# Reordering the Pool-accumulated modulation units, with the second shift reduced inside the attention phase

A Trainium2 kernel in raw Bass, reviewed for correctness before it was run.

## The reference

~~~python
import math
import jax, jax.numpy as jnp
from jax import lax
import numpy as np
D_MODEL = 2048
BATCH = 1
SEQ = 256
DEPTH = 1
CHUNK = 64
EPS = 1e-6
ATTN_WIDTH = D_MODEL // 2
HEAD_DIM = 64
N_Q_HEADS = ATTN_WIDTH // HEAD_DIM
N_KV_HEADS = max(1, N_Q_HEADS // 8)
Q_PER_KV = N_Q_HEADS // N_KV_HEADS
WINDOW = 128
WINDOW_CHUNKS = max(1, WINDOW // CHUNK)
KEY_BLOCK = WINDOW_CHUNKS * CHUNK
RET_WIDTH = D_MODEL - ATTN_WIDTH
RET_HEAD_DIM = 256
N_RET_HEADS = RET_WIDTH // RET_HEAD_DIM
D_FF = 4 * D_MODEL
KV_WIDTH = N_KV_HEADS * HEAD_DIM
IN_COLS = ATTN_WIDTH + 2 * KV_WIDTH + 4 * RET_WIDTH
N_MOD = 6
kernel_name = "hybrid_swa_sink_retention_block"
def _alibi_slopes(n_heads):
    return np.array([2.0 ** (-8.0 * (h + 1) / n_heads) for h in range(n_heads)], dtype=np.float32)
def _retention_log_gammas(n_heads):
    return np.log(1.0 - 2.0 ** (-5.0 - np.arange(n_heads, dtype=np.float64))).astype(np.float32)
def rmsnorm(x, g):
    xf = x.astype(jnp.float32)
    y = xf * lax.rsqrt(jnp.mean(xf * xf, axis=-1, keepdims=True) + EPS)
    return (y * g.astype(jnp.float32)).astype(x.dtype)
def modulate(h, shift, scale):
    return h * (1.0 + scale[:, None, :]) + shift[:, None, :]
def _band(t, n_chunks):
    parts = []
    for w in range(WINDOW_CHUNKS - 1, -1, -1):
        shifted = jnp.pad(t, ((0, 0), (w, 0), (0, 0), (0, 0), (0, 0)))[:, :n_chunks]
        parts.append(shifted)
    return jnp.concatenate(parts, axis=2)
def sliding_window_attention(q, k, v, sinks):
    b, t = q.shape[0], q.shape[1]
    n_chunks = t // CHUNK
    qc = q.reshape(b, n_chunks, CHUNK, N_KV_HEADS, Q_PER_KV, HEAD_DIM)
    kb = _band(k.reshape(b, n_chunks, CHUNK, N_KV_HEADS, HEAD_DIM), n_chunks)
    vb = _band(v.reshape(b, n_chunks, CHUNK, N_KV_HEADS, HEAD_DIM), n_chunks)
    scores = jnp.einsum('bcqhgd,bckhd->bchgqk', qc, kb).astype(jnp.float32) * (HEAD_DIM ** -0.5)
    q_pos = (WINDOW_CHUNKS - 1) * CHUNK + np.arange(CHUNK)
    k_pos = np.arange(KEY_BLOCK)
    dist = jnp.asarray(np.abs(q_pos[:, None] - k_pos[None, :]).astype(np.float32))
    slopes = jnp.asarray(_alibi_slopes(N_Q_HEADS)).reshape(N_KV_HEADS, Q_PER_KV)
    scores = scores - slopes[:, :, None, None] * dist
    key_chunk = jnp.arange(n_chunks)[:, None] - (WINDOW_CHUNKS - 1) + jnp.asarray(k_pos // CHUNK)[None, :]
    valid = (key_chunk >= 0)[None, :, None, None, None, :]
    scores = jnp.where(valid, scores, jnp.float32(-1e30))
    s = sinks.astype(jnp.float32).reshape(N_KV_HEADS, Q_PER_KV)[None, None, :, :, None, None]
    m = jnp.maximum(jnp.max(scores, axis=-1, keepdims=True), s)
    p = jnp.exp(scores - m)
    probs = p / (jnp.sum(p, axis=-1, keepdims=True) + jnp.exp(s - m))
    out = jnp.einsum('bchgqk,bckhd->bcqhgd', probs.astype(v.dtype), vb)
    return out.reshape(b, t, N_Q_HEADS * HEAD_DIM)
def retention(q, k, v):
    b, t = q.shape[0], q.shape[1]
    n_chunks = t // CHUNK
    f32 = jnp.float32
    def to_chunks(a):
        return a.astype(f32).reshape(b, n_chunks, CHUNK, N_RET_HEADS, RET_HEAD_DIM).transpose(1, 0, 3, 2, 4)
    qc, kc, vc = to_chunks(q), to_chunks(k) * (RET_HEAD_DIM ** -0.5), to_chunks(v)
    log_g = jnp.asarray(_retention_log_gammas(N_RET_HEADS))
    idx = jnp.arange(CHUNK, dtype=f32)
    intra_decay = jnp.exp(log_g[:, None, None] * jnp.abs(idx[:, None] - idx[None, :]))
    cross_decay = jnp.exp(log_g[:, None] * (idx + 1.0))
    state_decay = jnp.exp(log_g[:, None] * (CHUNK - 1.0 - idx))
    chunk_decay = jnp.exp(log_g * CHUNK)
    def step(state, xs):
        qi, ki, vi = xs
        a = jnp.einsum('bhqd,bhkd->bhqk', qi, ki) * intra_decay[None]
        o = jnp.einsum('bhqk,bhkv->bhqv', a, vi)
        o = o + jnp.einsum('bhqd,bhdv->bhqv', qi, state) * cross_decay[None, :, :, None]
        state = state * chunk_decay[None, :, None, None] + jnp.einsum(
            'bhkd,bhkv->bhdv', ki * state_decay[None, :, :, None], vi)
        return state, o
    s0 = jnp.zeros((b, N_RET_HEADS, RET_HEAD_DIM, RET_HEAD_DIM), f32)
    _, outs = lax.scan(step, s0, (qc, kc, vc))
    return outs.transpose(1, 0, 3, 2, 4).reshape(b, t, N_RET_HEADS, RET_HEAD_DIM)
def head_group_norm(y, g):
    mu = jnp.mean(y, axis=-1, keepdims=True)
    var = jnp.mean(jnp.square(y - mu), axis=-1, keepdims=True)
    yn = (y - mu) * lax.rsqrt(var + EPS)
    return yn.reshape(y.shape[0], y.shape[1], -1) * g.astype(jnp.float32)
def setup_inputs(seed: int = 0) -> dict:
    key = jax.random.key(seed)
    ks = jax.random.split(key, 16)
    f32 = jnp.float32
    nrm = lambda k, shape, s: jax.random.normal(k, shape, f32) * s
    return {
        "x": nrm(ks[0], (BATCH, SEQ, D_MODEL), 1.0),
        "c": nrm(ks[1], (BATCH, D_MODEL), 1.0),
        "w_ada": nrm(ks[2], (DEPTH, D_MODEL, N_MOD * D_MODEL), 0.5 * D_MODEL ** -0.5),
        "b_ada": nrm(ks[3], (DEPTH, N_MOD * D_MODEL), 0.01),
        "g_mix": 1.0 + nrm(ks[4], (DEPTH, D_MODEL), 0.02),
        "w_in": nrm(ks[5], (DEPTH, D_MODEL, IN_COLS), D_MODEL ** -0.5),
        "beta_attn": 1.0 + nrm(ks[6], (DEPTH, ATTN_WIDTH), 0.02),
        "sinks": nrm(ks[7], (DEPTH, N_Q_HEADS), 1.0),
        "g_ret": 1.0 + nrm(ks[8], (DEPTH, RET_WIDTH), 0.02),
        "w_out": nrm(ks[9], (DEPTH, D_MODEL, D_MODEL), D_MODEL ** -0.5),
        "g_ffn": 1.0 + nrm(ks[10], (DEPTH, D_MODEL), 0.02),
        "w1": nrm(ks[11], (DEPTH, D_MODEL, D_FF), D_MODEL ** -0.5),
        "w2": nrm(ks[12], (DEPTH, D_FF, D_MODEL), D_FF ** -0.5),
        "g_final": 1.0 + nrm(ks[13], (D_MODEL,), 0.02),
    }
def reference(x, c, w_ada, b_ada, g_mix, w_in, beta_attn, sinks, g_ret, w_out, g_ffn, w1, w2, g_final):
    b, t, _ = x.shape
    for layer in range(DEPTH):
        mod = c @ w_ada[layer] + b_ada[layer]
        sh1, sc1, gt1, sh2, sc2, gt2 = jnp.split(mod, N_MOD, axis=-1)
        h = modulate(rmsnorm(x, g_mix[layer]), sh1, sc1)
        proj = h @ w_in[layer]
        cuts = np.cumsum([ATTN_WIDTH, KV_WIDTH, KV_WIDTH, RET_WIDTH, RET_WIDTH, RET_WIDTH])
        qa, ka, va, qr, kr, vr, gr = jnp.split(proj, cuts, axis=-1)
        ya = sliding_window_attention(
            qa.reshape(b, t, N_Q_HEADS, HEAD_DIM),
            ka.reshape(b, t, N_KV_HEADS, HEAD_DIM),
            va.reshape(b, t, N_KV_HEADS, HEAD_DIM),
            sinks[layer]) * beta_attn[layer]
        yr = retention(qr.reshape(b, t, N_RET_HEADS, RET_HEAD_DIM),
                       kr.reshape(b, t, N_RET_HEADS, RET_HEAD_DIM),
                       vr.reshape(b, t, N_RET_HEADS, RET_HEAD_DIM))
        yr = (jax.nn.silu(gr.astype(jnp.float32)) * head_group_norm(yr, g_ret[layer])).astype(x.dtype)
        y = jnp.concatenate([ya.astype(x.dtype), yr], axis=-1) @ w_out[layer]
        x = x + gt1[:, None, :] * y
        h2 = modulate(rmsnorm(x, g_ffn[layer]), sh2, sc2)
        f = jnp.square(jax.nn.relu(h2 @ w1[layer])) @ w2[layer]
        x = x + gt2[:, None, :] * f
    return rmsnorm(x, g_final)
_drawn_inputs = setup_inputs
def setup_inputs(seed=0):
    import zlib
    import numpy as np
    out = dict(_drawn_inputs(seed))
    spreads = {}
    factors = {'b_ada': 2.878,
     'g_mix': 5.408,
     'beta_attn': 25.723,
     'sinks': 8.0,
     'g_ret': 38.336,
     'g_ffn': 18.901,
     'g_final': 7.88}
    for name, (base, spread) in spreads.items():
        noise = np.random.default_rng([zlib.crc32(name.encode()), seed]).standard_normal(out[name].shape)
        drawn = base * np.exp(spread * noise) if base else spread * noise
        out[name] = __import__('jax').numpy.asarray(drawn.astype(out[name].dtype))
    for name, factor in factors.items():
        out[name] = (out[name] * factor).astype(out[name].dtype)
    return out
~~~

## The kernel before

This version passed the check below.

Parts that the change does not touch are left out, as marked.

~~~python
from contextlib import ExitStack
import numpy as np
import concourse.bass as bass
from concourse import mybir
F32 = mybir.dt.float32
F32R = mybir.dt.float32r
ACT = mybir.ActivationFunctionType
ALU = mybir.AluOpType
AX_X = mybir.AxisListType.X
P = 128
D = 2048
T = 256
TT = T // P
KT = D // P
CHUNK = 64
HEAD = 64
KV_COLS = 128
ATTN = D // 2
RET_HEAD = 256
RET_HEADS = (D - ATTN) // RET_HEAD
PAIRS = ATTN // P
FF = 4 * D
EPS = 1e-6
IN_COLS = ATTN + 2 * KV_COLS + 4 * (D - ATTN)
G = 2048
STAGES = 4
FEAT_COLS = 256
TOK_COLS = 512
STRIPS = D // TOK_COLS
# ... lines 30 to 35 left out
HALF = KT // 2
# ... lines 37 to 42 left out
JOBS = w_in_jobs(0, []) + w_in_jobs(HALF, [("tok", VR0 + TOK_COLS, 0, KT)])
JOBS += [("out_attn", TOK_COLS * n, 0, HALF) for n in range(STRIPS)]
JOBS += [("out_ret", TOK_COLS * n, HALF, HALF) for n in range(STRIPS)]
J_B = len(w_in_jobs(0, []))
J_BQ, J_BV1, J_BQKR, J_BGR, J_BVR = J_B + 1, J_B + 5, J_B + 6, J_B + 14, J_B + 16
J_OA = J_BVR + 1
J_OR = J_OA + STRIPS
J_MLP = J_OR + STRIPS
N_GROUPS = [nk // (8 if kind == "feat" else 4) for kind, _, _, nk in JOBS]
FIRST = [sum(N_GROUPS[:j]) for j in range(len(JOBS) + 1)]
LAST_GROUP = [f - 1 for f in FIRST[1:]]
G_B, G_OA = FIRST[J_B], FIRST[J_OA]
SILU_AT = [G_OA - 2, G_OA - 1, G_OA, G_OA + 1, G_OA + 2, G_OA + 5]
SUPER = FF // D
G_MLP = FIRST[J_MLP]
F_JOBS = D // FEAT_COLS
B_GROUPS = 2 * F_JOBS
T_GROUPS = 4
SH1, SC1, GT1, SH2, SC2, GT2 = (n * D for n in range(6))
POOL_UNITS = [(GT1, 0), (SH2, 1), (SC2, 1), (GT2, 0)]
PRE = 2 * KT
ITEMS = [("tile", n) for n in range(KT)]
for _g in range(FIRST[J_MLP]):
    while sum(i[0] == "tile" for i in ITEMS) < KT + min(KT, 1 + _g * 6 // 7):
        ITEMS.append(("tile", sum(i[0] == "tile" for i in ITEMS)))
    ITEMS.append(("group", _g))
ITEM_OF_GROUP = [i for i, item in enumerate(ITEMS) if item[0] == "group"]
ITEM_OF_TILE = [i for i, item in enumerate(ITEMS) if item[0] == "tile"]
ADA_5, ADA_3 = 35, 47
ADA_START = 16
ADA_BEFORE_MLP = 3 * KT + 2
VEC_PIECES = [(0, 0), (0, 1), (0, 2), (0, 3), (1, 0), (1, 1)]
POOL_PIECES = [(1, 2), (1, 3)]
V_MIX, V_FFN, V_BETA, V_GRET, V_C = 0, 16, 32, 40, 48
def key_count(t):
    return P * (t + 1)
def build(nc, x, c, w_ada, b_ada, g_mix, w_in, beta_attn, sinks, g_ret, w_out, g_ffn, w1, w2,
          g_final, consts, decay_in, out):
    with ExitStack() as ctx:
        base = 16512
# ... lines 83 to 89 left out
        def sem(name):
            return ctx.enter_context(nc.semaphore(name))
# ... lines 92 to 147 left out
        ps_job = ctx.enter_context(nc.psum_tensor("ps_job", [P, 4, 512], F32))
        ps = ctx.enter_context(nc.psum_tensor("ps", [P, 4, 512], F32))
# ... lines 150 to 234 left out
        def _(sp):
            def load_group(src, slot, read):
                if not isinstance(read, int) or read > 0:
                    sp.wait_ge(lo_ready, read)
                sp.dma_start(stage[:, slot, :].rearrange("p (k n) -> p k n", k=src.shape[1]), src).then_inc(stage_full[slot], 16)
            def ada_source(m):
                return w_ada[0, (m % KT) * P:(m % KT + 1) * P, POOL_UNITS[m // KT][0]:POOL_UNITS[m // KT][0] + D]
            def load_tile(m):
                if ada_prev(m) >= 0:
                    sp.wait_ge(ada_used, ada_prev(m) + 1)
                sp.dma_start(ada_slots[ada_slot(m)], ada_source(m)).then_inc(ada_full[ada_slot(m)], 16)
            sources = [group_source(j, q) for j in range(J_MLP) for q in range(N_GROUPS[j])]
            for i, (what, n) in enumerate(ITEMS):
# ... lines 248 to 250 left out
                else:
                    src = sources[n]
                    for m in ada_loads[n]:
                        if m == 3:
                            sp.wait_ge(turned, 8)
                        if m == 4:
                            sp.wait_ge(act_ready, 4)
                        load_tile(m)
                        if m == ADA_5 + 2:
                            sp.wait_ge(ada_used, ADA_5)
                            sp.dma_start(x_sb[:, :, :], x_v).then_inc(x_reloaded, 16)
                load_group(src, i % STAGES, i - STAGES + 1)
                if (what, n) == ("group", G_OA + 3):
                    sp.wait_ge(pv_done, PAIRS)
                    sp.dma_start(decay[:, :, :], decay_in.rearrange("h p n -> p h n")).then_inc(decay_loaded, 16)
            def w1_groups(row, g0):
                for u in range(4):
# ... lines 268 to 270 left out
            def w1_block(s, g0, m0=0):
                with sp.Fori(m0, F_JOBS // 2) as m:
                    w1_groups(s * D + m * (2 * FEAT_COLS), g0 + m * 4)
            def w2_block(s, g0, with_ada):
                def job(n, n_static):
                    if with_ada:
                        m = ADA_BEFORE_MLP + 2 + n_static
                        sp.wait_ge(ada_used, s * 4 + (m - 1))
                        rows = w_ada_v[:, bass.ds(s * 4 + (m % KT), 1), GT2:GT2 + D].rearrange("p a n -> p (a n)")
                        sp.dma_start(ada_slots[ada_slot(m)], rows).then_inc(ada_full[ada_slot(m)], 16)
                    for q in range(T_GROUPS):
                        src = w2_v[:, bass.ds(s * KT + 4 * q, 4), bass.ds(n * TOK_COLS, TOK_COLS)]
# ... lines 283 to 287 left out
                else:
                    with sp.Fori(0, STRIPS) as n:
                        job(n, None)
            w1_groups(0, G_MLP)
            load_tile(ADA_BEFORE_MLP)
            load_tile(ADA_BEFORE_MLP + 1)
            w1_block(0, G_MLP, 1)
            with sp.Fori(0, SUPER - 1) as s:
                w2_block(s, G_MLP + 16 + s * 32, True)
                w1_block(s + 1, G_MLP + 32 + s * 32)
            w2_block(SUPER - 1, G_MLP + 16 + (SUPER - 1) * 32, False)
            sp.wait_ge(mod_ready, 4)
            sp.dma_start(acc[:, 1, :], g_final.rearrange("(a n) -> a n", a=1).to_broadcast([P, D])).then_inc(gfin_loaded, 16)
            def store(t, n):
                sp.dma_start(out_v[:, t, n * TOK_COLS:(n + 1) * TOK_COLS], x_sb[:, t, n * TOK_COLS:(n + 1) * TOK_COLS]).then_inc(out_stored, 16)
            for i, (t, n) in enumerate(VEC_PIECES):
                sp.wait_ge(out_ready, i + 1)
                store(t, n)
                if i % 3 == 2:
                    sp.wait_ge(pool_out, i // 3 + 1)
                    store(*POOL_PIECES[i // 3])
            sp.wait_ge(out_stored, 16 * TT * STRIPS)
        @block.gpsimd
        def _(pool):
            zeroed, biased = 0, [0, 0]
            def load_bias(dst, col, a):
                pool.dma_start(dst, b_ada[0:1, col:col + dst.shape[1]]).then_inc(bias_loaded[a], 16)
                biased[a] += 1
            def zero(a):
                nonlocal zeroed
                nc.gpsimd.memset(acc[:, a, :], 0.0).then_inc(acc_zeroed, 1)
                zeroed += 1
                pool.wait_ge(acc_zeroed, zeroed)
            for a in range(2):
                zero(a)
                load_bias(acc[0:1, a, 0:D // 2], SH1 + a * (D // 2), a)
                load_bias(acc[0:1, a, D // 2:D], SC1 + a * (D // 2), a)
            nc.gpsimd.memset(ones[:, :], 1.0).then_inc(ones_set, 1)
            for u, (col, a) in enumerate(POOL_UNITS):
                if col == GT2:
                    pool.wait_ge(gate_spread, STRIPS)
                elif col == GT1:
                    pool.wait_ge(mod_summed, 1)
                elif col == SH2:
                    pool.wait_ge(mod_summed, 2)
                else:
                    pool.wait_ge(mod_summed, 3)
                zero(a)
                load_bias(acc[0:1, a, :], col, a)
                pool.wait_ge(bias_loaded[a], 16 * biased[a])
                for k in range(KT):
                    n = u * KT + k
                    pool.wait_ge(ada_scaled, n + 1)
                    nc.gpsimd.tensor_tensor(acc[:, a, :], ada_slots[ada_slot(n)], acc[:, a, :], ALU.add).then_inc(ada_used, 1)
                    pool.wait_ge(ada_used, n + 1)
                    if n == 3 * KT + 3:
                        pool.wait_ge(squares, 2 + 2 * STRIPS)
                        nc.gpsimd.memset(f_acc[:, :, :], 0.0).then_inc(f_zeroed, 1)
            pool.wait_ge(gfin_loaded, 16)
            for i, (t, n) in enumerate(POOL_PIECES):
                cols = slice(n * TOK_COLS, (n + 1) * TOK_COLS)
                pool.wait_ge(act_scaled, i + 1)
                nc.gpsimd.tensor_tensor(x_sb[:, t, cols], x_sb[:, t, cols], acc[:, 1, cols], ALU.mult).then_inc(pool_out, 1)
        @block.scalar
        def _(act):
            act.dma_start(vec_rows[V_MIX:V_MIX + KT, :], g_mix.rearrange("a (k p) -> (a k) p", p=P)).then_inc(vec_loaded, 16)
            act.dma_start(vec_rows[V_FFN:V_FFN + KT, :], g_ffn.rearrange("a (k p) -> (a k) p", p=P)).then_inc(vec_loaded, 16)
            act.dma_start(vec_rows[V_BETA:V_BETA + 8, :], beta_attn.rearrange("a (k p) -> (a k) p", p=P)).then_inc(vec_loaded, 16)
            act.dma_start(vec_rows[V_GRET:V_GRET + 8, :], g_ret.rearrange("a (k p) -> (a k) p", p=P)).then_inc(vec_loaded, 16)
            act.dma_start(vec_rows[V_C:V_C + KT, :], c.rearrange("a (k p) -> (a k) p", p=P)).then_inc(vec_loaded, 16)
            act.dma_start(cst[:, :], consts).then_inc(cst_loaded, 16)
            act.dma_start(x_sb[:, :, :], x_v).then_inc(x_loaded, 16)
            act.dma_start(sink_row, sinks.to_broadcast([P, 16])).then_inc(sinks_loaded, 16)
            act.wait_ge(x_loaded, 16)
            for t in range(TT):
                nc.scalar.activation(act_hl[:, 4 * t:4 * t + 4, :], x_sb[:, t, :].rearrange("p (k n) -> p k n", k=4), ACT.Square,
                                     accum_out=sq_sum[:, t:t + 1]).then_inc(squares, 1)
            def root(dst, src, n):
# ... lines 366 to 388 left out
            def copy_gate(n, spread):
                act.wait_ge(gate_spread, spread)
                if spread > 1:
                    act.wait_ge(x_updated, spread - 1)
# ... lines 393 to 432 left out
            def retention_head(h):
                act.wait_ge(ret_turned, h + 1)
                if h == 0:
                    act.wait_ge(group_used, G_OA)
                for e in range(2):
                    k = 2 * h + e
                    nc.scalar.activation(act_hl[:, PAIRS + k, 0:T], ps[:, h, e * T:(e + 1) * T], ACT.Copy,
                                         scale=vec_T[:, V_GRET + k:V_GRET + k + 1]).then_inc(ret_hi, 1)
            for j in range(J_MLP):
                for q in range(N_GROUPS[j]):
# ... lines 443 to 459 left out
                    if g in (LAST_GROUP[J_BGR] + 3, LAST_GROUP[J_BGR + 1] + 3):
# ... lines 461 to 463 left out
                        if n == 0:
                            act.wait_ge(scores_done, PAIRS)
                        nc.scalar.activation(gate_sig[:, :, cols], gate[:, :, cols], ACT.Exp, scale=-1.0).then_inc(gate_exp, 1)
                    if g == G_OA + 4:
                        root(gn_std, gn_var, 2)
# ... lines 469 to 480 left out
            static_group(G_MLP + 1)
            act.wait_ge(mod_ready, 4)
            for k in range(KT):
                if k % 2 == 0:
                    act.wait_ge(turned, 8 + k // 2 + 1)
                nc.scalar.activation(h2_T[:, k, :], ps[:, (k // 2) % 4, (k % 2) * T:(k % 2 + 1) * T], ACT.Identity,
                                     bias=shift2[:, k:k + 1], scale=scale2[:, k:k + 1]).then_inc(h_ready, 1)
            def fills(g0, u):
                return (PRE + g0 + u) // STAGES + 1
# ... lines 490 to 498 left out
            PB = J_MLP % 2
# ... lines 500 to 550 left out
            for t, n in POOL_PIECES:
                cols = slice(n * TOK_COLS, (n + 1) * TOK_COLS)
                nc.scalar.activation(x_sb[:, t, cols], x_sb[:, t, cols], ACT.Copy, scale=rstd[:, t:t + 1]).then_inc(act_scaled, 1)
        @block.tensor
        def _(pe):
            pe.wait_ge(vec_loaded, 80)
            pe.wait_ge(cst_loaded, 16)
            nc.tensor.transpose(ps[:, 0, 0:64], vec_rows[:, :], ident[0:64, 0:64]).then_inc(vec_turned, 1)
            def turn_normed(first):
                for r in range(8):
# ... lines 561 to 573 left out
            turn_normed(True)
            def sum_mod(a, bank, col):
                for k in range(KT):
                    last = nc.tensor.matmul(ps[:, bank, col + k:col + k + 1], acc[:, a, k * P:(k + 1) * P], ones[:, 0:1], start=True, stop=True)
                last.then_inc(mod_summed, 1)
            pe.wait_ge(ones_set, 1)
            pe.wait_ge(turned_out, 8)
# ... lines 581 to 601 left out
            def token_group(src, k0, ring, pair, first_group, last_group):
                for k in range(4):
                    for t in range(TT):
# ... lines 605 to 608 left out
                        wl = w_lo[:, ring, k * TOK_COLS:(k + 1) * TOK_COLS]
                        nc.tensor.matmul(o, a_hi, wh, start=first_group and k == 0, stop=False)
                        nc.tensor.matmul(o, a_hi, wl, start=False, stop=False)
                        last = nc.tensor.matmul(o, a_lo, wh, start=False, stop=last_group and k == 3)
                last.then_inc(group_used, 1)
            def spread_kv():
                pe.wait_ge(evacuated, J_B + 1)
                for e in range(2):
                    for half in range(2):
                        last = nc.tensor.matmul(ps[half * 64:half * 64 + 64, 0, e * T:(e + 1) * T], ident[:, e * 64:e * 64 + 64],
                                                tmp[:, 0, :], start=True, stop=True, skip_group_check=True)
                last.then_inc(kv_spread, 1)
                for t in range(TT):
                    last = nc.tensor.transpose(ps[:, 1, t * P:(t + 1) * P], tmp[:, 1, t * P:(t + 1) * P], ident)
                last.then_inc(kv_spread, 1)
            def scores(b):
                pe.wait_ge(evacuated, J_BQ + b // 2 + 1)
                if b:
                    pe.wait_ge(logits_ready, b)
                if b == 0:
                    pe.wait_ge(scaled_keys, 1)
                    pe.wait_ge(kv_ready, 1)
                for t in range(TT):
                    nk = key_count(t)
                    for e in range(2):
                        last = nc.tensor.matmul(ps[:, e, P * t:P * t + nk], q_T[64 * e:64 * e + 64, b, t * P:(t + 1) * P],
                                                k_dup[64 * e:64 * e + 64, b // 4, 0:nk], start=True, stop=True)
                last.then_inc(scores_done, 1)
            def turn_probs(b):
                pe.wait_ge(probs_ready, b + 1)
                if b:
                    pe.wait_ge(att_ready, b)
                for e in range(2):
                    for m in range(2):
                        s = slice(256 + e * 256 + m * P, 256 + e * 256 + (m + 1) * P)
                        nc.tensor.transpose(ps[:, 2, e * 256 + m * P:e * 256 + (m + 1) * P], probs[b % 2][:, s], ident)
                for e in range(2):
                    last = nc.tensor.transpose(ps[:, 3, e * P:(e + 1) * P], probs[b % 2][:, e * P:(e + 1) * P], ident)
                last.then_inc(probs_turned, 1)
            def probs_values(b):
                pe.wait_ge(probs_T_ready, 2 * b + 2)
                kv = slice(64 * (b // 4), 64 * (b // 4) + 64)
                for e in range(2):
                    o = ps[64 * e:64 * e + 64, 3, 256:512]
                    nc.tensor.matmul(o[:, 0:P], v_att[:, 0, kv], probs_T[:, e * P:(e + 1) * P], start=True, stop=True)
                    for m in range(2):
                        s = slice(256 + e * 256 + m * P, 256 + e * 256 + (m + 1) * P)
                        last = nc.tensor.matmul(o[:, P:2 * P], v_att[:, m, kv], probs_T[:, s], start=(m == 0), stop=(m == 1))
                last.then_inc(pv_done, 1)
            def ret_qk(h):
                for m in range(2):
                    for e in range(2):
                        o = ps[:, h, 0:T] if m == 0 else ps[:, h, T:T + P]
                        last = nc.tensor.matmul(o, qk_ret[:, PAIRS + 2 * h + e, m * P:(m + 1) * P],
                                                qk_ret[:, 2 * h + e, m * P:T], start=(e == 0), stop=(e == 1))
                last.then_inc(qk_done, 1)
            def ret_values(h):
                v0, v1 = (v_ret[:, h // 2, t, (h % 2) * RET_HEAD:(h % 2 + 1) * RET_HEAD] for t in range(TT))
                nc.tensor.matmul(ps[:, h, 0:256], decay[:, h, 0:P], v0, start=True, stop=True)
                nc.tensor.matmul(ps[:, h, 256:512], decay[:, h, P:2 * P], v0, start=True, stop=False)
                nc.tensor.matmul(ps[:, h, 256:512], decay[:, h, 2 * P:3 * P], v1, start=False, stop=True).then_inc(ret_done, 1)
            def turn_ret(h):
                pe.wait_ge(ret_normed, h + 1)
                for e in range(2):
                    for t in range(TT):
                        last = nc.tensor.transpose(ps[:, h, e * T + t * P:e * T + (t + 1) * P],
                                                   gate[:, t, (2 * h + e) * P:(2 * h + e + 1) * P], ident)
                last.then_inc(ret_turned, 1)
            def spread_gate(n, bank):
                nc.tensor.matmul(ps[:, bank, :], ones[:, :], acc[:, 0, n * 512:(n + 1) * 512], start=True, stop=True).then_inc(gate_spread, 1)
            for j in range(J_MLP):
                kind, _, k0, _ = JOBS[j]
                for q in range(N_GROUPS[j]):
                    g = FIRST[j] + q
                    pe.wait_ge(lo_ready, ITEM_OF_GROUP[g] + 1)
                    if q == 0 and jobs_out_before(j):
                        pe.wait_ge(evacuated, jobs_out_before(j))
                    if g == 0:
                        pe.wait_ge(act_ready, 2)
                    if g == G_B:
                        pe.wait_ge(act_ready, 4)
                    if g == G_OA:
                        pe.wait_ge(att_ready, PAIRS // 2)
                    if g == G_OA + 1:
                        pe.wait_ge(att_ready, PAIRS)
                    if j == J_OR:
# ... lines 695 to 699 left out
                    if g == G_B - 2:
                        pe.wait_ge(lo_ready, ITEM_OF_TILE[2 * KT - 1] + 1)
                        sum_mod(1, 2, 0)
                    if g == G_B + 1:
                        spread_kv()
                    if pair_at(g, 6) is not None:
                        probs_values(pair_at(g, 6))
                    if pair_at(g, 5) is not None:
                        turn_probs(pair_at(g, 5))
                    if pair_at(g, 1) is not None:
                        scores(pair_at(g, 1))
                    if g == G_OA:
                        pe.wait_ge(att_ready, PAIRS)
                        pe.wait_ge(ada_used, 2 * KT)
                        sum_mod(1, 3, 384)
                        for h in range(RET_HEADS):
                            if h == 3:
                                pe.wait_ge(mod_ready, 3)
                            ret_qk(h)
                    if g == G_OA + 1:
                        pe.wait_ge(qk_decayed, RET_HEADS)
                        pe.wait_ge(evacuated, J_OA)
                        for h in range(RET_HEADS):
                            ret_values(h)
                    if g in (G_OA + 4, G_OA + 5):
                        turn_ret(2 * (g - G_OA - 4))
                        turn_ret(2 * (g - G_OA - 4) + 1)
                    if j >= J_OR - 1 and j < J_MLP - 1 and q == 1:
                        n = j + 1 - J_OR
                        if n == 0:
                            pe.wait_ge(ret_ready, 2 * RET_HEADS)
                            pe.wait_ge(ada_used, KT)
                        if n >= 2:
                            pe.wait_ge(gate_copied, n - 1)
                        spread_gate(n, n % 2)
                    if j == J_MLP - 1 and q == 0:
                        pe.wait_ge(ada_used, 3 * KT)
                        sum_mod(1, 3, 0)
            pe.wait_ge(mod_ready, 4)
            pe.wait_ge(normed, 2)
            turn_normed(False)
            PB = J_MLP % 2
            def w1_two(g, j, first):
                for jj in range(2):
                    for q in range(2):
                        u = 2 * jj + q
                        pe.wait_ge(lo_ready, PRE + 1 + u + g)
                        if q == 0:
                            pe.wait_ge(evacuated, j - 1 + jj)
                        if first and jj == 0:
                            pe.wait_ge(act_ready, 4 + 2 * (q + 1))
                        feature_group(8 * q, u % 2, (PB + jj) % 2, q == 1)
            def w1_block(g0, j0, first):
                if first:
                    w1_two(g0, j0, True)
                    with pe.Fori(1, F_JOBS // 2) as m:
                        w1_two(g0 + m * 4, j0 + m * 2, False)
# ... lines 757 to 759 left out
            def w2_block(g0, j0, blocks_done, last):
                for jj in range(STRIPS):
                    for q in range(T_GROUPS):
# ... lines 763 to 770 left out
                        if last and q == 0:
                            if jj == 0:
                                pe.wait_ge(ada_used, 4 * KT)
                            if jj >= 2:
                                pe.wait_ge(gate_copied, STRIPS + jj - 1)
# ... lines 776 to 782 left out
        def _(dve):
# ... lines 784 to 791 left out
            def sum_tile(n):
# ... lines 793 to 798 left out
                nc.vector.scalar_tensor_tensor(out=acc[:, a, :], in0=stage[:, item % STAGES, :], scalar=vec_T[:, V_C + k:V_C + k + 1],
                                               in1=acc[:, a, :], op0=ALU.mult, op1=ALU.add).then_inc(lo_ready, 1)
            def row_norm(total, roots):
                nc.vector.tensor_scalar(mean_sq, total, 1.0 / D, EPS, ALU.mult, ALU.add).then_inc(var_ready, 1)
                dve.wait_ge(std_ready, roots)
                link(nc.vector.reciprocal(rstd, std))
# ... lines 805 to 829 left out
            def take_modulation(half):
                bank, k = 2 * half, 8 * half
                dve.wait_ge(mod_summed, half + 1)
                link(nc.vector.tensor_copy(shift1[:, k:k + 8], ps[:, bank, 0:8]))
                nc.vector.scalar_tensor_tensor(out=scale1[:, k:k + 8], in0=ps[:, bank, 8:16], scalar=1.0, in1=vec_T[:, V_MIX + k:V_MIX + k + 8],
                                               op0=ALU.add, op1=ALU.mult).then_inc(mod_ready, 1)
                dve.wait_ge(mod_ready, half + 1)
            take_modulation(0)
            dve.wait_ge(turned_out, 8)
            def modulate(q):
                for k in range(4 * q, 4 * q + 4):
                    nc.vector.tensor_scalar(xn_T[:, k, :], xn_T[:, k, :], scale1[:, k:k + 1], shift1[:, k:k + 1],
                                            ALU.mult, ALU.add).then_inc(h_ready, 1)
            def modulated_tail(source, q, hi):
                dve.wait_ge(mod_hi, hi)
# ... lines 845 to 850 left out
                nc.vector.tensor_tensor(w_lo[:, ring, :], stage[:, slot, :], w_hi[:, ring, :].bitcast(F32), ALU.subtract).then_inc(lo_ready, 1)
            modulate(0)
            modulate(1)
            sum_tile(KT)
            modulated_tail(xn_T, 0, 1)
            modulated_tail(xn_T, 1, 2)
            split_group(0, ITEM_OF_GROUP[0] % STAGES, 0, 1)
            def sum_cross(dst, pair, crossed):
                dve.wait_ge(cross_copied, crossed)
                nc.vector.tensor_tensor(dst, ps_job[:, 2 * pair:2 * pair + 2, 0:T], tmp[:, :, :], ALU.add).then_inc(evacuated, 1)
            def logits(b):
                dve.wait_ge(scores_done, b + 1)
                for t in range(TT):
                    nk, at = key_count(t), 256 * t
                    for e in range(2):
                        h = 2 * b + e
                        slope = 2.0 ** (-8.0 * (h + 1) / (2 * PAIRS))
                        last = nc.vector.scalar_tensor_tensor(out=probs[b % 2][:, at + e * nk:at + (e + 1) * nk], in0=dist[:, P * t:P * t + nk],
                                                              scalar=float(np.float32(slope)), in1=ps[:, e, P * t:P * t + nk],
                                                              op0=ALU.mult, op1=ALU.add)
                        if (t, e) != (TT - 1, 1):
                            steps[0] += 1
                            last.then_inc(vec_step, 1)
                link(last)
                for t in range(TT):
# ... lines 876 to 880 left out
                link(last)
                link(nc.vector.scalar_tensor_tensor(out=nmax, in0=mx, scalar=-1.0, in1=nsink4[:, 4 * b:4 * b + 4], op0=ALU.mult, op1=ALU.min))
                nc.vector.tensor_tensor(d_sink, sink4[:, 4 * b:4 * b + 4], nmax, ALU.add).then_inc(logits_ready, 1)
            def normalise(b):
# ... lines 885 to 897 left out
            def attention_tail(b):
                dve.wait_ge(att_hi, b + 1)
                nc.vector.scalar_tensor_tensor(out=act_hl[:, b, T:2 * T], in0=ps[:, 3, 256:512], scalar=vec_T[:, V_BETA + b:V_BETA + b + 1],
                                               in1=act_hl[:, b, 0:T].bitcast(F32), op0=ALU.mult, op1=ALU.subtract).then_inc(att_ready, 1)
            def silu_gate(step):
                n, part = step // 3, step % 3
# ... lines 904 to 924 left out
            def group_norm(h):
# ... lines 926 to 929 left out
                for t in range(TT):
# ... lines 931 to 933 left out
                    nc.vector.scalar_tensor_tensor(out=s, in0=ps[:, h, t * 256:(t + 1) * 256], scalar=bn2[:, 2 * i:2 * i + 1],
                                                   in1=s, op0=ALU.subtract, op1=ALU.mult).then_inc(vec_step, 1)
                dve.wait_ge(vec_step, steps[0])
                for t in range(TT):
# ... lines 938 to 944 left out
            def retention_tail(h):
                dve.wait_ge(ret_hi, 2 * h + 2)
                for e in range(2):
                    k = 2 * h + e
                    nc.vector.scalar_tensor_tensor(out=act_hl[:, PAIRS + k, T:2 * T], in0=ps[:, h, e * T:(e + 1) * T],
                                                   scalar=vec_T[:, V_GRET + k:V_GRET + k + 1], in1=act_hl[:, PAIRS + k, 0:T].bitcast(F32),
                                                   op0=ALU.mult, op1=ALU.subtract).then_inc(ret_ready, 1)
            def gated_strip(part, n, spread):
                s = slice(n * 512, (n + 1) * 512)
# ... lines 954 to 963 left out
            def add_residual(part, n, j, pair, used):
# ... lines 965 to 967 left out
                steps[0] += 1
                nc.vector.tensor_tensor(part[:, 0, s], ps_job[:, 2 * pair, :], gate_n, ALU.mult).then_inc(vec_step, 1)
                nc.vector.tensor_tensor(part[:, 1, s], ps_job[:, 2 * pair + 1, :], gate_n, ALU.mult).then_inc(evacuated, 1)
                dve.wait_ge(vec_step, steps[0])
                dve.wait_ge(evacuated, j + 1)
                nc.vector.tensor_tensor(x_sb[:, :, s], x_sb[:, :, s], part[:, :, s], ALU.add).then_inc(x_updated, 1)
            def take_out(j):
                kind, c0, k0, nk = JOBS[j]
# ... lines 976 to 989 left out
            for j in range(J_MLP):
                for q in range(N_GROUPS[j]):
# ... lines 992 to 1013 left out
                        dve.wait_ge(kv_spread, 2)
                        nc.vector.tensor_copy(v_att[:, :, :], ps[:, 1, 0:256].rearrange("p (t n) -> p t n", t=2)).then_inc(kv_ready, 1)
                    if pair_at(g, 3) is not None:
                        logits(pair_at(g, 3))
                    if g == G_OA + 2:
                        dve.wait_ge(decay_loaded, 16)
                        for h in range(RET_HEADS):
                            dve.wait_ge(qk_done, h + 1)
                            nc.vector.tensor_tensor(decay[:, h, :], ps[:, h, 0:384], decay[:, h, :], ALU.mult).then_inc(qk_decayed, 1)
                    for step, at in enumerate(SILU_AT):
                        if g == at:
                            silu_gate(step)
                    if g == G_OA + 1:
                        dve.wait_ge(mod_summed, 3)
                        nc.vector.tensor_copy(shift2, ps[:, 3, 384:384 + KT]).then_inc(mod_ready, 1)
                    if g == G_OA + 3:
                        group_stats()
                    if g in (G_OA + 4, G_OA + 5):
                        group_norm(2 * (g - G_OA - 4))
                        group_norm(2 * (g - G_OA - 4) + 1)
                    if g in (G_OA + 6, G_OA + 7):
                        retention_tail(2 * (g - G_OA - 6))
                        retention_tail(2 * (g - G_OA - 6) + 1)
                    if j >= J_OR and q == 1:
                        gated_strip(y_part, j - J_OR, j - J_OR + 1)
            split_group(G_MLP, G_MLP % STAGES, 0, G_MLP + 1)
            take_out(J_MLP - 1)
            dve.wait_ge(mod_summed, 4)
            nc.vector.scalar_tensor_tensor(out=scale2, in0=ps[:, 3, 0:KT], scalar=1.0, in1=vec_T[:, V_FFN:V_FFN + KT],
                                           op0=ALU.add, op1=ALU.mult).then_inc(mod_ready, 1)
            dve.wait_ge(squares, 2 + 2 * STRIPS)
            link(nc.vector.tensor_reduce(bn2[:, 0:2], sq_sum.rearrange("p (t n) -> p t n", t=TT), AX_X, ALU.add))
# ... lines 1046 to 1053 left out
            PB = J_MLP % 2
            def hidden(n, crossed, j_done, pair):
                sum_cross(tmp[:, :, :], pair, crossed)
                dve.wait_ge(evacuated, j_done)
                nc.vector.scalar_tensor_tensor(out=tmp[:, :, :], in0=tmp[:, :, :], scalar=0.0, in1=tmp[:, :, :],
                                               op0=ALU.max, op1=ALU.mult).then_inc(hid_f32, 1)
            def hidden_tail(n, k0):
                dve.wait_ge(hid_hi, n + 1)
                nc.vector.tensor_tensor(hid_hl[:, bass.ds(k0, 2), T:2 * T], tmp[:, :, :], hid_hl[:, bass.ds(k0, 2), 0:T].bitcast(F32),
                                        ALU.subtract).then_inc(hid_ready, 1)
            N_FEAT = 0
# ... lines 1065 to 1109 left out
            with dve.Fori(0, SUPER - 1) as s:
                w2_block(G_MLP + 16 + s * 32, J_MLP + 8 + s * 12, 7 + s * 8, False)
                w1_first(8 + s * 8, G_MLP + 32 + s * 32, J_MLP + 12 + s * 12, True)
                w1_rest(8 + s * 8, G_MLP + 32 + s * 32, J_MLP + 12 + s * 12)
            gl, jl = G_MLP + 16 + 32 * (SUPER - 1), J_MLP + 8 + 12 * (SUPER - 1)
            w2_block(gl, jl, 8 * SUPER - 1, True)
            add_residual(f_acc, STRIPS - 1, jl + 3, (PB + 3) % 2, gl + 16)
            dve.wait_ge(squares, 2 + 4 * STRIPS)
            link(nc.vector.tensor_reduce(bn2[:, 0:2], sq_sum.rearrange("p (t n) -> p t n", t=TT), AX_X, ALU.add))
            row_norm(bn2[:, 0:2], 4).then_inc(normed, 1)
            dve.wait_ge(normed, 3)
            dve.wait_ge(gfin_loaded, 16)
            for t, n in VEC_PIECES:
                cols = slice(n * TOK_COLS, (n + 1) * TOK_COLS)
                nc.vector.scalar_tensor_tensor(out=x_sb[:, t, cols], in0=x_sb[:, t, cols], scalar=rstd[:, t:t + 1],
                                               in1=acc[:, 1, cols], op0=ALU.mult, op1=ALU.mult).then_inc(out_ready, 1)
_INS = ["x", "c", "w_ada", "b_ada", "g_mix", "w_in", "beta_attn", "sinks", "g_ret", "w_out", "g_ffn", "w1", "w2", "g_final"]
def shape_constants():
    tok = np.arange(T)
    consts = np.zeros((P, P + 384), np.float32)
    consts[:, 0:P] = np.eye(P)
    for t in range(TT):
        q = tok[t * P:(t + 1) * P, None]
        k = tok[None, 0:P * (t + 1)]
        behind = q // CHUNK - k // CHUNK
        keep = (behind >= 0) & (behind <= 1)
        consts[:, P + P * t:P + P * t + P * (t + 1)] = np.where(keep, -np.abs(q - k), -1e34)
    log_g = np.log(1.0 - 2.0 ** (-5.0 - np.arange(RET_HEADS, dtype=np.float64)))
# ... lines 1138 to 1144 left out
def kernel(**inputs):
# ... lines 1146 to 1150 left out
    args = [nc.dram_tensor(n, a.shape, mybir.dt.from_np(a.dtype), kind="ExternalInput").ap() for n, a in arrays.items()]
    out = nc.dram_tensor("out_y", (1, T, D), F32, kind="ExternalOutput").ap()
# ... lines 1153 to 1156 left out
~~~

## The change

The second shift (SH2) becomes the first unit the Pool engine accumulates, ahead of the first gate. Its column sums are then ready during attention and no longer hold the PE at the start of the output projection. Shifts and scales now use accumulator half 0 and gates use half 1, so each half is refilled as soon as its last reader is done. The SH2 reduction goes into spare columns of a score bank at pair 5, and DVE copies it out with that pair's logits. The final gain vector moves to half 0.

~~~diff
--- before.py
+++ after.py
@@ -51,16 +51,17 @@
 N_GROUPS = [nk // (8 if kind == "feat" else 4) for kind, _, _, nk in JOBS]
 FIRST = [sum(N_GROUPS[:j]) for j in range(len(JOBS) + 1)]
 LAST_GROUP = [f - 1 for f in FIRST[1:]]
 G_B, G_OA = FIRST[J_B], FIRST[J_OA]
+SH2_PAIR = 5
 SILU_AT = [G_OA - 2, G_OA - 1, G_OA, G_OA + 1, G_OA + 2, G_OA + 5]
 SUPER = FF // D
 G_MLP = FIRST[J_MLP]
 F_JOBS = D // FEAT_COLS
 B_GROUPS = 2 * F_JOBS
 T_GROUPS = 4
 SH1, SC1, GT1, SH2, SC2, GT2 = (n * D for n in range(6))
-POOL_UNITS = [(GT1, 0), (SH2, 1), (SC2, 1), (GT2, 0)]
+POOL_UNITS = [(SH2, 0), (GT1, 1), (SC2, 0), (GT2, 1)]
 PRE = 2 * KT
 ITEMS = [("tile", n) for n in range(KT)]
 for _g in range(FIRST[J_MLP]):
     while sum(i[0] == "tile" for i in ITEMS) < KT + min(KT, 1 + _g * 6 // 7):
@@ -296,9 +297,9 @@
                 w2_block(s, G_MLP + 16 + s * 32, True)
                 w1_block(s + 1, G_MLP + 32 + s * 32)
             w2_block(SUPER - 1, G_MLP + 16 + (SUPER - 1) * 32, False)
             sp.wait_ge(mod_ready, 4)
-            sp.dma_start(acc[:, 1, :], g_final.rearrange("(a n) -> a n", a=1).to_broadcast([P, D])).then_inc(gfin_loaded, 16)
+            sp.dma_start(acc[:, 0, :], g_final.rearrange("(a n) -> a n", a=1).to_broadcast([P, D])).then_inc(gfin_loaded, 16)
             def store(t, n):
                 sp.dma_start(out_v[:, t, n * TOK_COLS:(n + 1) * TOK_COLS], x_sb[:, t, n * TOK_COLS:(n + 1) * TOK_COLS]).then_inc(out_stored, 16)
             for i, (t, n) in enumerate(VEC_PIECES):
                 sp.wait_ge(out_ready, i + 1)
@@ -325,14 +326,10 @@
             nc.gpsimd.memset(ones[:, :], 1.0).then_inc(ones_set, 1)
             for u, (col, a) in enumerate(POOL_UNITS):
                 if col == GT2:
                     pool.wait_ge(gate_spread, STRIPS)
-                elif col == GT1:
-                    pool.wait_ge(mod_summed, 1)
-                elif col == SH2:
-                    pool.wait_ge(mod_summed, 2)
                 else:
-                    pool.wait_ge(mod_summed, 3)
+                    pool.wait_ge(mod_summed, u + 1)
                 zero(a)
                 load_bias(acc[0:1, a, :], col, a)
                 pool.wait_ge(bias_loaded[a], 16 * biased[a])
                 for k in range(KT):
@@ -346,9 +343,9 @@
             pool.wait_ge(gfin_loaded, 16)
             for i, (t, n) in enumerate(POOL_PIECES):
                 cols = slice(n * TOK_COLS, (n + 1) * TOK_COLS)
                 pool.wait_ge(act_scaled, i + 1)
-                nc.gpsimd.tensor_tensor(x_sb[:, t, cols], x_sb[:, t, cols], acc[:, 1, cols], ALU.mult).then_inc(pool_out, 1)
+                nc.gpsimd.tensor_tensor(x_sb[:, t, cols], x_sb[:, t, cols], acc[:, 0, cols], ALU.mult).then_inc(pool_out, 1)
         @block.scalar
         def _(act):
             act.dma_start(vec_rows[V_MIX:V_MIX + KT, :], g_mix.rearrange("a (k p) -> (a k) p", p=P)).then_inc(vec_loaded, 16)
             act.dma_start(vec_rows[V_FFN:V_FFN + KT, :], g_ffn.rearrange("a (k p) -> (a k) p", p=P)).then_inc(vec_loaded, 16)
@@ -624,8 +621,11 @@
             def scores(b):
                 pe.wait_ge(evacuated, J_BQ + b // 2 + 1)
                 if b:
                     pe.wait_ge(logits_ready, b)
+                if b == SH2_PAIR:
+                    pe.wait_ge(ada_used, KT)
+                    sum_mod(0, 0, 384)
                 if b == 0:
                     pe.wait_ge(scaled_keys, 1)
                     pe.wait_ge(kv_ready, 1)
                 for t in range(TT):
@@ -674,9 +674,9 @@
                         last = nc.tensor.transpose(ps[:, h, e * T + t * P:e * T + (t + 1) * P],
                                                    gate[:, t, (2 * h + e) * P:(2 * h + e + 1) * P], ident)
                 last.then_inc(ret_turned, 1)
             def spread_gate(n, bank):
-                nc.tensor.matmul(ps[:, bank, :], ones[:, :], acc[:, 0, n * 512:(n + 1) * 512], start=True, stop=True).then_inc(gate_spread, 1)
+                nc.tensor.matmul(ps[:, bank, :], ones[:, :], acc[:, 1, n * 512:(n + 1) * 512], start=True, stop=True).then_inc(gate_spread, 1)
             for j in range(J_MLP):
                 kind, _, k0, _ = JOBS[j]
                 for q in range(N_GROUPS[j]):
                     g = FIRST[j] + q
@@ -709,13 +709,9 @@
                     if pair_at(g, 1) is not None:
                         scores(pair_at(g, 1))
                     if g == G_OA:
                         pe.wait_ge(att_ready, PAIRS)
-                        pe.wait_ge(ada_used, 2 * KT)
-                        sum_mod(1, 3, 384)
                         for h in range(RET_HEADS):
-                            if h == 3:
-                                pe.wait_ge(mod_ready, 3)
                             ret_qk(h)
                     if g == G_OA + 1:
                         pe.wait_ge(qk_decayed, RET_HEADS)
                         pe.wait_ge(evacuated, J_OA)
@@ -727,15 +723,15 @@
                     if j >= J_OR - 1 and j < J_MLP - 1 and q == 1:
                         n = j + 1 - J_OR
                         if n == 0:
                             pe.wait_ge(ret_ready, 2 * RET_HEADS)
-                            pe.wait_ge(ada_used, KT)
+                            pe.wait_ge(ada_used, 2 * KT)
                         if n >= 2:
                             pe.wait_ge(gate_copied, n - 1)
                         spread_gate(n, n % 2)
                     if j == J_MLP - 1 and q == 0:
                         pe.wait_ge(ada_used, 3 * KT)
-                        sum_mod(1, 3, 0)
+                        sum_mod(0, 3, 0)
             pe.wait_ge(mod_ready, 4)
             pe.wait_ge(normed, 2)
             turn_normed(False)
             PB = J_MLP % 2
@@ -859,8 +855,11 @@
                 dve.wait_ge(cross_copied, crossed)
                 nc.vector.tensor_tensor(dst, ps_job[:, 2 * pair:2 * pair + 2, 0:T], tmp[:, :, :], ALU.add).then_inc(evacuated, 1)
             def logits(b):
                 dve.wait_ge(scores_done, b + 1)
+                if b == SH2_PAIR:
+                    dve.wait_ge(mod_summed, 3)
+                    nc.vector.tensor_copy(shift2, ps[:, 0, 384:384 + KT]).then_inc(mod_ready, 1)
                 for t in range(TT):
                     nk, at = key_count(t), 256 * t
                     for e in range(2):
                         h = 2 * b + e
@@ -1022,11 +1021,8 @@
                             nc.vector.tensor_tensor(decay[:, h, :], ps[:, h, 0:384], decay[:, h, :], ALU.mult).then_inc(qk_decayed, 1)
                     for step, at in enumerate(SILU_AT):
                         if g == at:
                             silu_gate(step)
-                    if g == G_OA + 1:
-                        dve.wait_ge(mod_summed, 3)
-                        nc.vector.tensor_copy(shift2, ps[:, 3, 384:384 + KT]).then_inc(mod_ready, 1)
                     if g == G_OA + 3:
                         group_stats()
                     if g in (G_OA + 4, G_OA + 5):
                         group_norm(2 * (g - G_OA - 4))
@@ -1121,9 +1117,9 @@
             dve.wait_ge(gfin_loaded, 16)
             for t, n in VEC_PIECES:
                 cols = slice(n * TOK_COLS, (n + 1) * TOK_COLS)
                 nc.vector.scalar_tensor_tensor(out=x_sb[:, t, cols], in0=x_sb[:, t, cols], scalar=rstd[:, t:t + 1],
-                                               in1=acc[:, 1, cols], op0=ALU.mult, op1=ALU.mult).then_inc(out_ready, 1)
+                                               in1=acc[:, 0, cols], op0=ALU.mult, op1=ALU.mult).then_inc(out_ready, 1)
 _INS = ["x", "c", "w_ada", "b_ada", "g_mix", "w_in", "beta_attn", "sinks", "g_ret", "w_out", "g_ffn", "w1", "w2", "g_final"]
 def shape_constants():
     tok = np.arange(T)
     consts = np.zeros((P, P + 384), np.float32)
~~~

## The check

The check is the build for the chip, then a run in the instruction-level simulator with its race detector on. The run must end, and the outputs must be finite and agree with the reference within bounds. The ways it can end:

A. it passes
B. a data race: two accesses to the same memory (SBUF, PSUM or DRAM) that nothing orders, a PSUM bank conflict among them
C. a semaphore race: a wait that different increments can meet, or an increment or clear that is not ordered with a wait and can change what the wait sees
D. deadlock or hang: instructions wait on each other for ever, whether the build finds the cycle, the simulator stops, or the run times out
E. NaN or inf turns up in an output or on the way
F. wrong values: finite, but they differ from the reference by more than the check allows
G. a read of memory that was never written or still holds another tile's data, or an access out of bounds
H. the build refuses the kernel: no space, an operand or instruction that the hardware rules do not allow, or a check of the builder such as low-precision accumulation
I. the chip stops the program with an error

## The review, before the run

**Accumulator halves.** Unit by unit, in the new order:
- u=0, SH2 in half 0. `pool.wait_ge(mod_summed, u + 1)` is 1, after PE has read the first startup half from `acc[:, 0]`.
- u=1, GT1 in half 1. It waits for 2, after `sum_mod(1, 2, 0)`.
- u=2, SC2 in half 0. It waits for 3, the new SH2 reduction from half 0.
- u=3, GT2 in half 1. It waits for `gate_spread` STRIPS, and `spread_gate` now reads `acc[:, 1]`.

Every refill follows its last reader. The g_final DMA into half 0 waits for `mod_ready` 4, hence for `mod_summed` 4, the SC2 read. Both final multiplies use `acc[:, 0, cols]`. The static loads take columns from `POOL_UNITS`. The dynamic w2 loads hard-code GT2, which is still unit 3.

**Counts.** `ada_used` waits match the new order: SH2 at KT, GT1 at 2*KT, SC2 at 3*KT, GT2 at 4*KT. `bias_loaded[a]` reaches 48 and then 64 for each half, tracked by `biased`. `mod_summed` rises 1, 2, 3, 4 in PE order. `mod_ready` 3 now comes from `logits(5)`, after both `take_modulation` halves. The final waits for 4 need all four increments, so ACT's read of `shift2` is ordered.

**PSUM bank 0.** Scores occupy columns 0:128 and 128:384, so 384:400 is free. `sum_mod(0, 0, 384)` comes after `pe.wait_ge(logits_ready, b)`, so DVE has finished pair 4 in that bank. The score matmuls follow on PE. DVE copies only after `scores_done` 6 and `mod_summed` 3, so no PE write is in flight in the bank. Later `start=True` matmuls clear bits, not data, as the Trainium skill's PSUM page says. The 16 single-column matmuls of `sum_mod` already relied on that.

**The next write to bank 0.** `scores(6)` waits for `logits_ready` 6, incremented by a DVE instruction behind the copy. `ret_values(0)` later overwrites 384:400, behind still later DVE increments. Nothing waits directly for `mod_ready` 3 any more, so this rests on DVE completing in order. The passing kernel already uses that: six final DVE multiplies increment `out_ready` back to back, and SP stores piece i on `out_ready, i + 1`. Dropping the `h == 3` wait is safe, since bank 3 no longer holds SH2 and `att_ready` PAIRS covers its attention readers.

**Deadlock.** This is the place of least trust, because `ada_loads`, `pair_at` and the ACT scaling schedule are not shown. PE now needs 16 tiles at `scores(5)`.
- G_B is 19, G_OA is 42 and G_MLP is 58. About 50 tiles from group 16 gives roughly 1.2 per group, so tile 15 falls near group 29.
- ACT waits for `scores_done` PAIRS at group 40, and attention ends near G_OA. That suggests two groups per pair and puts `scores(5)` near group 33.
- A two-slot weight ring would let ACT run about one group past the blocked PE, while SP stages further ahead. Tile 15's load and scaling should therefore not depend on pair 5.
- Pool needs only `mod_summed` 1 for these tiles, which is long past.
- The old wait for 32 tiles at group 42 was tighter and passed. SC2 is now released earlier than before, and the later ada thresholds have at least the old room.

**Early write of `shift2`.** It moves from G_OA + 1 into attention. If its storage aliased live attention statistics, values would break. Its definition is hidden, but nothing visible suggests an alias.

**Numerics and shapes.** The sums, dtypes and bias row are unchanged. `shift2` receives the same 16 columns, from another bank.

Chances: A 86%, B 5%, C 1%, D 4%, E 0.5%, F 2%, G 0.5%, H 0.5%, I 0.5%.

Forecast: A.

## The result

The version passed the check.

## Which parts matter

Each of these was run through the same check:

- the change without its part at lines 300 to 334 (from `sp.dma_start(acc[:, 1, :], g_final.rearrange("(a n) -> a n", a=1).to_b`) of the kernel before: failed with a data race ("RaceCondition: Single-core race (core 0) / READ(acc_61) without proper synchronization with prior op WRITE(acc_61) that updates gfin_loaded to 16, but this READ only waited on gfin_loaded >= 0. The prior op is SDMA packets on HWDGE queue of SP (qSPDynamicHW) engines 0,1,2,3,4,5,6,7,8,9,10,11,12,13,14,15 (#284 on engine 0). / Prior Instruction I-702 :  SP DMACopy wait:S[mod_ready]>=4 out=[dt.float32@acc_61_set+2048:[[4096, 128], [1, 2048]]] in=[dt.float32@in_g_final_set:[[0, 128], [1, 2048]]] queue=qSPDynamicHW mode=Copy oob_is_err=True cce_op=AluOpType.b")
- the change without its part at lines 678 to 717 (from `nc.tensor.matmul(ps[:, bank, :], ones[:, :], acc[:, 0, n * 512:(n + 1)`) of the kernel before: failed with a data race ("RaceCondition: Single-core race (core 0) / READ(acc_61) without proper synchronization with prior op WRITE(acc_61) which is Pool instruction #60, but this READ is only synchronized with Pool instructions through #56. / Prior Instruction I-870 :  PL TensorTensor wait:S[ada_scaled]>=42 out=[dt.float32@acc_61_set:[[4096, 128], [1, 2048]]] in=[dt.float32@ada_62_set:[[4096, 128], [1, 2048]], dt.float32@acc_61_set:[[4096, 128], [1, 2048]]] op=AluOpType.add  update:S[ada_used]++1")
- the change without its part at lines 863 to 1125 (from `for t in range(TT):`) of the kernel before: failed with a data race ("PsumBankConflict: PSUM bank conflict (core 0): DVE READ(ps) and the earlier PE WRITE(ps) both use PSUM bank 7, partitions 0-31, and nothing orders them: the earlier instruction is PE instruction #1887 and engine DVE is only synchronized with PE instructions through #1847. Two engines may not access one 2048-byte PSUM bank within the same 32-partition quadrant at the same time, reads included and whether or not their bytes overlap (here partitions 0-127 on PE and 0-127 on DVE): the bank is one single-ported RAM per partition and the hardware does not arbi")

## Why

The change moves three things together: which half of `acc` each unit uses, when SH2 is reduced, and which PSUM bank and `ada_used` count go with it (its `mod_summed` count stays 3). It holds because writers, readers and waits moved in step. The three runs with a part left out show the cost when they do not.

**Half 1 and the final gain.** GT2 is now unit 3 in half 1, so g_final goes to half 0. There `sp.wait_ge(mod_ready, 4)` puts it behind scale2, hence behind SC2's reduction, the last earlier reader of half 0.
- Without the part at lines 300 to 334, the DMA kept `acc[:, 1, :]`. The tool reports the write at `acc_61_set+2048`, which is half 1, and a READ that had waited only for `gfin_loaded >= 0`.
- The message does not name the reader. GT2's accumulation and its `spread_gate` are the printed users of half 1 at that stage.
- That part also restores the old Pool waits. By reading, those values still fit the new order: SH2 waits for 2, GT1 for 1, SC2 for 3. The DMA target is therefore the likely sole cause. The two pieces were not run apart.

**The gate's half.** `spread_gate` must read `acc[:, 1, ...]`, behind `pe.wait_ge(ada_used, 2 * KT)`.
- Without the part at lines 678 to 717 it read half 0. The unordered Pool write waits for `ada_scaled` >= 42, so n = 41, u = 2, k = 9: a tile of SC2, still being added into half 0.
- The other printed PE reader of half 0 in that phase, `sum_mod(0, 3, 0)`, waits for 3*KT = 48, so `spread_gate` is the reader by elimination among the printed readers.
- That part also restores `sum_mod(1, 3, 384)` with its wait at G_OA, and the `h == 3` wait. That reduction reads half 1, so it is not this reader. The pieces were not run apart.

**Reading SH2 out.** `dve.wait_ge(mod_summed, 3)` must stand where the third increment means that these columns are ready and their bank is quiet. In `logits(5)` the DVE has also waited for `scores_done` 6, which covers `sum_mod(0, 0, 384)` and the score matmuls after it on PE.
- Without the part at lines 863 to 1125 the copy stayed at G_OA + 1 and read `ps[:, 3, 384:384 + KT]`. Count 3 had already been met at pair 5, and the wait did not cover PE's retention writes to that bank, which the dropped `h == 3` wait for `mod_ready` 3 had held behind the copy. The detector reported a conflict on PSUM bank 7, DVE synchronised only through PE #1847 against #1887.
- `ps` follows the four banks of `ps_job`, so bank 7 is `ps[:, 3]` if allocation is in order.
- The wait text is the same in both places. The copy's place and bank differ.
- That part also puts the DVE's final multiplies back on `acc[:, 1, cols]`. The reported conflict is in `ps` and does not involve them.

**Bank 0 at pair 5.** Scores use columns 0:128 and 128:384, so 384:400 is free. `pe.wait_ge(logits_ready, b)` ends the DVE's reads of pair 4 before `sum_mod` writes. A later overwrite of bank 0 waits for DVE increments that stand behind the copy. Placing `sum_mod` before that wait could set PE writes against DVE reads in one bank (not run).

**Refilling half 0.** `pool.wait_ge(mod_summed, u + 1)` gives 3 for SC2, the SH2 reduction itself. With a wait of 2 this line would no longer order Pool's clear of half 0 behind PE's read; whether the hidden load schedule would still order it was not run.

**Deadlock.** PE now needs 16 tiles at `scores(5)`. The pass shows that these arrive without that pair. Not settled: how much margin the hidden load schedule leaves, whether the change saves time, and whether the `POOL_UNITS` line, the new `sum_mod(0, 0, 384)`, the wait of 2*KT or `sum_mod(0, 3, 0)` would each fail alone.

## On a chip

No chip run is shown, so timing and any gain remain open. The Trainium skill's PSUM page says a real bank collision is not arbitrated and raises `PSUM_COLLISION`; the bank 0 order therefore rests on the semaphores read in the code and on the simulator's detector agreeing with them.

## The review in hindsight

The forecast was right. The step that decided it was walking the four units by half and matching each refill, `spread_gate` and the g_final DMA to the last reader of that half; the first two runs with a part left out fail in that bookkeeping, on `acc`.

The bank 0 paragraph was also sound. It fixed the free columns and ordered the copy by "`scores_done` 6 and `mod_summed` 3". The third run confirms why the copy's place mattered: with the old place, the same wait for 3 did not cover the writes in bank 7, and PE's `h == 3` wait no longer held them behind the copy. The review said that bank 3 no longer holds SH2, but did not spell out that an old reader left behind would pass its wait early.

The deadlock estimate was marked as an inference from hidden schedules, and the pass bears it out. The 4% on deadlock and the caution over the storage of `shift2` were reasonable given the lines left out. No real flaw shows.

## What to carry to other kernels

When the order of units through a shared buffer changes, list every reader and writer of each half, late reuses such as a final DMA included, and move them all; one left behind on the old half was a data race in two of the runs. When a producer moves earlier, recheck every wait on its counter: a wait with the same number in the old place can be met too soon and then no longer orders what it used to. For PSUM, check the whole bank and not only the columns, since other columns of the same bank and quadrant conflict too.
